# A change to a kernel

A Trainium2 kernel in raw Bass. Each change is traced through the code before it is run; then its result is given, and at the end why.

## The inputs

From the reference program:

~~~python
D_MODEL = 1024
BATCH = 1
SEQ = 256
DEPTH = 1
CHUNK = 64
MEM_LEN = 256
CONV_DIM = D_MODEL
CONV_WIDTH = 3
SB_HEADS = 16
SB_HEAD_DIM = 64
SB_DIM = SB_HEADS * SB_HEAD_DIM
SB_BLOCK = 128
X_HEADS = 4
X_HEAD_DIM = 256
X_DIM = X_HEADS * X_HEAD_DIM
N_BRANCH = 3
D_FF = 4 * D_MODEL
EPS = 1e-6
IN_SPLITS = [CONV_DIM, CONV_DIM, CONV_DIM, SB_DIM, SB_DIM, SB_DIM, X_DIM, N_BRANCH * D_MODEL]
IN_COLS = int(sum(IN_SPLITS))
DEPTH_2 = 2
FOX_HEADS = 8
FOX_HEAD_DIM = 64
FOX_WIDTH = FOX_HEADS * FOX_HEAD_DIM
RET_HEADS = 4
RET_HEAD_DIM = 128
RET_WIDTH = RET_HEADS * RET_HEAD_DIM
MIX_WIDTH = FOX_WIDTH + RET_WIDTH
IN_COLS_2 = 3 * FOX_WIDTH + FOX_HEADS + 4 * RET_WIDTH
D_FF_2 = 4 * D_MODEL
Q_BLOCK = 128
RET_CHUNK = 128
ROPE_BASE = 10000.0
LN_EPS = 1e-5
GN_EPS = 1e-5
DEEPNORM_ALPHA = (2 * DEPTH_2) ** 0.25
DEEPNORM_BETA = (8 * DEPTH_2) ** -0.25
_drawn_inputs = setup_inputs
def setup_inputs(seed=0):
    out = dict(first_inputs(seed))
    for name, value in second_inputs(seed + 1).items():
        if name != "x":
            out[name + "_2"] = value
    return out
def setup_inputs(seed=0):
    import zlib
    import numpy as np
    out = dict(_drawn_inputs(seed))
    spreads = {}
    factors = {'g_mix': 2.689,
     'g_mem': 8.0,
     'q_norm_g': 8.0,
     'k_norm_g': 8.0,
     'g_mlp': 3.034,
     'ret_gn_g_2': 8.0}
    for name, (base, spread) in spreads.items():
        noise = np.random.default_rng([zlib.crc32(name.encode()), seed]).standard_normal(out[name].shape)
        drawn = base * np.exp(spread * noise) if base else spread * noise
        out[name] = __import__('jax').numpy.asarray(drawn.astype(out[name].dtype))
    for name, factor in factors.items():
        out[name] = (out[name] * factor).astype(out[name].dtype)
    return out
~~~

## The kernel

This version passes the check below. Parts that the changes do not touch are left out, as marked.

~~~python
import numpy as np
import concourse.bass as bass
from concourse import mybir
from contextlib import ExitStack
F32 = mybir.dt.float32
F32R = mybir.dt.float32r
ALU = mybir.AluOpType
ACT = mybir.ActivationFunctionType
AX = mybir.AxisListType
P = 128
D = 1024
T = 256
# ... lines 13 to 15 left out
LAYERS = 2
EPS_RMS, EPS_LN, EPS_GN = 1e-6, 1e-5, 1e-5
ALPHA = (2 * LAYERS) ** 0.25
# ... lines 19 to 27 left out
HALVES2 = 50
# ... lines 29 to 34 left out
N_MLP, N_END, N_LN = 0, 1, 2
C_ID, C_PAST, C_KEEP, C_ONE, CONSTS1 = 0, 128, 256, 384, 640
C_COS, C_SIN, C_DECAY, C_CAUSAL, CONSTS2 = 0, 128, 384, 1408, 1792
class Steps:
# ... lines 39 to 43 left out
    def settle(self):
        self.eng.wait_ge(self.sem, self.base + self.n)
def build(nc, mem_t, x_t, x, w1, w2, rows1, rows2, rows3, par1, par2, con1, con2, turns, out):
    with ExitStack() as ctx:
        def sb(name, shape, dt=F32):
            return ctx.enter_context(nc.sbuf_tensor(name, shape, dt))
        def sem(name):
            return ctx.enter_context(nc.semaphore(name))
# ... lines 52 to 88 left out
        X = B2[:, :, :].rearrange("p a t -> p (a t)").rearrange("p (m n) -> p m n", m=2)
# ... lines 90 to 92 left out
        ln_rows = [B[:, :, :].rearrange("p a t -> p (a t)").rearrange("p (r n) -> p r n", r=2)
                   for B in (B3, B1)]
        stats = rs[:, 0, 0:64].rearrange("p (m n) -> p m n", m=2)
# ... lines 96 to 114 left out
        decay = con[:, C_DECAY:C_DECAY + 4 * T].rearrange("p (h n) -> p h n", h=4)
        causal = con[:, C_CAUSAL:C_CAUSAL + 384]
        gate_rows = soft[0:FOX_HEADS, 0, 0:T]
        gate_tmp = soft[0:FOX_HEADS, 1, 0:T]
        decays = rs[:, :, :].rearrange("p a t -> p (a t)")[0:FOX_HEADS, 256:512]
        bias = B6[:, :, :].rearrange("p h (t k) -> p h t k", t=2)
        sb_pt = B7[:, 0:3, :].rearrange("p a t -> p (a t)").rearrange("p (h n) -> p h n", h=2)
        fl = spb[:, 0, :, :]
        fpt = spb[:, 1, :, :]
        gps = ctx.enter_context(nc.psum_tensor("gps", [P, 4, 512], F32))
        aps = ctx.enter_context(nc.psum_tensor("aps", [P, 4, 512], F32))
        raw_loaded = [sem("raw_loaded0"), sem("raw_loaded1")]
        x_piece = [sem(f"x_piece{i}") for i in range(4)]
        w_piece = [sem(f"w_piece{i}") for i in range(8)]
# ... lines 129 to 135 stand in the diff
            hd_sq hd_var hd_log hd_r hd_z hd_tr hd_out up_low
            cx_s cx_max cx_exp cx_p cx_t cx_pt cx_o cx_oe ox_hi ox_lo
            mg mg_tr mg_hi mg_lo ffn_relu ffn_sq ffn_hi hidden
            wf_hi_ready wf_lo_ready f_mm f_top f_gate
            f_sp f_decay f_out f_in0 f_in1 fx_s fx_l fx_max fx_e fx_p fx_t fx_pt fx_o fx_ohi fx_oe
            rt_x rt_tr rt_c rg_sig rg_t rn_s rn_m rn_o gn_v gn_log gn_r gn_n gn_y gn_tr gn_hi gn_lo""".split()
        s = {n: sem(n) for n in names}
        block = ctx.enter_context(nc.Block())
        heads_ends = (MK + 1, MK + 3, XQ + 1, XQ + 3)
        heads = sqh
        hd_sum, hd_v, hd_tmp, hd_r0 = (small[:, i, 8:12] for i in range(4))
        hd_a, hd_r = small[:, 2, 12:16], small[:, 3, 12:16]
        def heads_bank(n, j):
            return aps[:, j if n < 3 else 2 + j, :]
        def acc(m, cp):
            return aps[:, 2 * m + cp, :]
        def wo_acc(m, cp):
            return gps[:, ((1, 2), (3, 0))[m][cp], :]
        def chunk(buf, m, j):
            return buf[:, m, 512 * j:512 * (j + 1)]
# ... lines 156 to 163 left out
        def ahead(n):
            return n % 2 == 0 or n == 2 * LAYERS - 1
        def aheads(n):
            return 2 * sum(ahead(i) for i in range(n))
        def residuals(n):
            return 4 * (N_LN + n) - aheads(n)
# ... lines 170 to 195 left out
        @block.sync
        def _(sp):
# ... lines 198 to 202 left out
            for k in range(KT):
                c = slice(k % 4 * 512, k % 4 * 512 + 512)
                sp.dma_start(raw[:, raw_slot(k // 4), c], w1[k // 4][:, c]).then_inc(w_piece[k], 16)
            sp.dma_start(cst[:, :], con1).then_inc(s["cst_loaded"], 16)
            for k in range(4):
                c = slice(k * 512, k * 512 + 512)
# ... lines 209 to 214 left out
            for k in range(4):
                c = slice(k * 512, k * 512 + 512)
# ... lines 217 to 233 left out
            sp.dma_start(X, x.rearrange("(m p) d -> p m d", p=P)).then_inc(s["x_loaded"], 16)
            def load_main(first, last):
                with sp.Fori(first, last) as i:
# ... lines 237 to 246 left out
            for ly in range(LAYERS):
                h0 = ly * HALVES2 + HALVES1
                def load_pair(i):
                    for a in range(2):
                        load(h0, 2 * i + a, w2[ly * HALVES2 + 2 * i + a])
                def load_rows(i):
                    sp.dma_start(ln_rows[i].rearrange("p r n -> p (r n)"),
# ... lines 254 to 269 left out
                load(h0, LFFN, w2[ly * HALVES2 + LFFN])
                sp.wait_ge(s["rn_o"], 2 * ly + 2)
                load_rows(0)
                load(h0, LFFN + 1, w2[ly * HALVES2 + LFFN + 1])
                sp.wait_ge(s["gn_lo"], 2 * ly + 2)
                load_rows(1)
                if ly + 1 < LAYERS:
                    sp.dma_start(lpar[:, :], par2[ly + 1]).then_inc(s["lpar_loaded"], 16)
                load_pair(10)
                load_pair(11)
                with sp.Fori(12, HALVES2 // 2) as i:
                    for a in range(2):
                        sp.wait_ge(s["lo_ready"], i * 2 + (h0 + a - 1))
                        sp.dma_start(raw[:, a, :], w2[i * 2 + (ly * HALVES2 + a)])\
                          .then_inc(raw_loaded[a], 16)
                if ly + 1 < LAYERS:
                    for a in range(2):
                        load(h0 + HALVES2, LFV + a, w2[(ly + 1) * HALVES2 + a])
            for m in range(2):
                for j in range(2):
                    sp.wait_ge(s["t_z"], 4 * (N_LN + 2 * LAYERS - 2) + 2 * m + j + 1)
                    sp.dma_start(out[m * P:(m + 1) * P, 512 * j:512 * (j + 1)], chunk(X, m, j))\
                      .then_inc(s["out_stored"], 16)
            sp.wait_ge(s["out_stored"], 64)
        @block.scalar
        def _(act):
            st = Steps(act, s["act_step"])
            def split(h0, l, start=False):
                act.wait_ge(raw_loaded[raw_slot(l)], raw_count(h0, l))
                if not start:
                    act.wait_ge(s["gemm_done"], h0 + (l - 3))
                act.activation(w_hi[:, ring(l), :], raw[:, raw_slot(l), :], ACT.Copy)\
                   .then_inc(s["hi_ready"], 1)
            def split_gates(n):
                act.wait_ge(s["lpar_loaded"], 16 * (n + 1))
                act.activation(wf_hi, lpar[:, W_F:PARAMS2], ACT.Copy).then_inc(s["wf_hi_ready"], 1)
            def bank(l, ringsize=3):
                return gps[:, l % ringsize, :]
            def two(ap):
                return ap.rearrange("p (a t) -> p a t", a=2)
            def evac(dst, src, done, scale=1.0):
                act.wait_ge(s["gemm_done"], done)
                act.activation(dst, src, ACT.Copy, scale=scale).then_inc(s["evac"], 1)
            def rsqrt_start(v, tmp, r0, done):
                st.mark(act.activation(tmp, v, ACT.Ln))
                st.settle()
                act.activation(r0, tmp, ACT.Exp, scale=-0.5).then_inc(done, 1)
# ... lines 317 to 322 left out
            def rms_hi(i, q, nbuf, hi):
                act.wait_ge(s["nt"], i * 4 + (q + 1))
                act.activation(hi[:, 2 * q:2 * q + 2, :], nbuf[:, 2 * q:2 * q + 2, 0:T], ACT.Copy)\
                   .then_inc(s["nhi"], 1)
            def turn_hi(n, i, hi):
                m, j = i // 2, i % 2
                act.wait_ge(s["t_tr"], 4 * n + i + 1)
                act.activation(operand(hi, m, j), four(turned(m, j)), ACT.Copy)\
                   .then_inc(s["nhi"], 1)
            def root_start(i, m):
                act.wait_ge(s["t_var"], 2 * i + m + 1)
                st.mark(act.activation(stats[:, m, 18:19], stats[:, m, 14:15], ACT.Ln))
                st.settle()
                act.activation(stats[:, m, 15:16], stats[:, m, 18:19], ACT.Exp, scale=-0.5)\
                   .then_inc(s["t_log"], 1)
            def mlp_norm():
                def squared(m, j):
                    act.wait_ge(s["resid"], 2 * m + j + 1)
                    act.activation(dump[:, j, :], chunk(X, m, j), ACT.Square, scale=1.0 / 32,
                                   accum_out=stats[:, m, 20 + j:21 + j]).then_inc(s["t_sq"], 1)
                squared(0, 0)
                squared(0, 1)
                root_start(0, 0)
                turn_hi(N_MLP, 0, R_hi)
                squared(1, 0)
                squared(1, 1)
                root_start(0, 1)
                turn_hi(N_MLP, 1, R_hi)
# ... lines 351 to 358 stand in the diff
                        if m == 0:
                            split(*amid)
                        turn_hi(N_LN + n, 2 * m + 1, hi)
            def up_low(h, l, uu, a):
                act.wait_ge(s["gemm_done"], h + (l + 1))
                act.wait_ge(s["ffn_sq"], uu - 1)
                for nt in range(2):
                    act.activation(staged[:, a, nt * T:(nt + 1) * T], wide_bank(a, nt)[:, T:2 * T], ACT.Copy)\
                       .then_inc(s["up_low"], 1)
            def up(uu, par_, a):
                act.wait_ge(s["ffn_sq"], uu + 1)
                t0 = 4 * par_ + 2 * a
                act.activation(Q_hi[:, t0:t0 + 2, :], two(hid_s[:, a, :]), ACT.Copy)\
                   .then_inc(s["ffn_hi"], 1)
            def up_relu(h0, l0, ub, m):
                act.wait_ge(s["gemm_done"], h0 + (l0 + m + 1))
# ... lines 375 to 377 left out
            def up_hi(n, ub, m):
                act.wait_ge(s["up_tr"], 2 * n + m + 1)
                act.activation(Q_hi[:, 0:4, m * P:(m + 1) * P], four(turned(0, m)), ACT.Copy)\
                   .then_inc(s["ffn_hi"], 1)
            def ffn(h0, l0, n):
# ... lines 383 to 404 left out
                for a in range(2):
                    up_low(h0, l0 + 26 + a, ub + (14 + a), a)
                    if n < LAYERS:
                        split(h0, l0 + 30 + a)
                    up(ub + (14 + a), 1, a)
                    if n == LAYERS:
                        split(h0, l0 + 30 + a)
                if n < LAYERS:
# ... lines 413 to 415 left out
            def sb_out(i):
                act.wait_ge(s["sb_o"], i + 1)
                act.activation(Q_hi[:, i, :], gps[:, 3, 0:T], ACT.Copy).then_inc(s["sb_ohi"], 1)
            def sb_full(i):
# ... lines 420 to 423 left out
                act.activation(b[:, :, 128:256], aps[:, 0:2, 128:256], ACT.Copy).then_inc(s["sb_full"], 1)
            def sb_logs(i):
# ... lines 426 to 430 left out
                st.settle()
                st.mark(act.activation(soft[:, :, :], soft[:, :, :], ACT.Exp, scale=-1.0))
                st.settle()
# ... lines 434 to 438 left out
            def sb_copy(i):
# ... lines 440 to 442 left out
                act.activation(sb_pt, aps[:, 2:4, 0:384], ACT.Copy).then_inc(s["sb_pt"], 1)
# ... lines 444 to 454 left out
            def cx_out(h):
                act.wait_ge(s["cx_o"], h + 1)
                act.activation(ox[:, 2 * h:2 * h + 2, :], two(aps[:, 2, :]), ACT.Copy)\
                   .then_inc(s["cx_oe"], 1)
            def cx_copy(h):
# ... lines 460 to 462 left out
                act.activation(xpt, aps[:, 3, :], ACT.Copy).then_inc(s["cx_pt"], 1)
            def cx_exp(h):
# ... lines 465 to 467 left out
                for t in range(2):
                    act.activation(xp[:, t, :], aps[:, h % 2, t * T:(t + 1) * T], ACT.Exp,
                                   bias=small[:, 1, 2 * h + t:2 * h + t + 1], scale=1.0 / 16,
# ... lines 471 to 475 left out
            def front_piece(k):
                c = slice(k % 4 * 512, k % 4 * 512 + 512)
                if k % 2 == 0:
                    act.wait_ge(x_piece[k // 2], 16)
                act.activation(Q_hi[:, k, :], B6[:, k, :], ACT.Identity, scale=par[:, G_MIX + k:G_MIX + k + 1])\
# ... lines 481 to 484 left out
                act.activation(w_hi[:, k // 4, c], raw[:, k // 4, c], ACT.Copy)\
                   .then_inc(s["hi_ready" if k % 4 == 3 else "front_hi"], 1)
            def values_out(j):
                for m in range(2):
                    act.wait_ge(s["gemm_done"], 2 * j + 2)
                    act.activation(chunk(vs, m, j), gps[:, 2 * j + m, :], ACT.Identity,
                                   scale=small[:, 3, 2 + m:3 + m]).then_inc(s["evac"], 1)
# ... lines 492 to 494 left out
            for k in range(4):
                c = slice(k * 512, k * 512 + 512)
# ... lines 497 to 500 left out
                act.activation(w_hi[:, ring(2), c], raw[:, raw_slot(2), c], ACT.Copy)\
# ... lines 502 to 521 left out
            for h in range(SQK, FFN1):
# ... lines 523 to 529 left out
                elif h < CC:
                    act.wait_ge(s["gemm_done"], h + 1)
                    for nt in range(2):
                        act.activation(qk_tile(h, nt), qk_bank(h, nt)[:, T:2 * T], ACT.Copy,
                                       scale=(0.125, 1.0)[h % 2]).then_inc(s["qk_low"], 1)
# ... lines 535 to 551 left out
                elif h < XQ:
                    if (h - MV) % 2:
                        for m in range(2):
                            evac(chunk(vx, m, (h - MV) // 2), bank(h - 1 + m), h + 1)
                elif h < WO1:
                    if (h - 36) % 4 == 1:
                        for m in range(2):
                            act.wait_ge(s["gemm_done"], h + 1)
# ... lines 560 to 566 left out
                if h in (GATED["conv"] + 4, WO1):
                    for m in range(2):
                        j = int(h == WO1)
                        act.wait_ge(s["mg_tr"], 2 * j + m + 1)
                        act.activation(operand(Q_hi, m, j), four(merged_turned(m, j)), ACT.Copy)\
# ... lines 572 to 602 left out
                if CV0 <= h < CV0 + 4:
                    i = h - CV0
                    act.wait_ge(s["gemm_done"], XQ)
                    act.wait_ge(s["conv_y"], i + 1)
                    act.activation(R_hi[:, 2 * i:2 * i + 2, :], y[:, 2 * i:2 * i + 2, :], ACT.Copy)\
# ... lines 608 to 617 left out
                if h == GATED["x"] - 1:
                    act.wait_ge(s["gemm_done"], h + 1)
                    act.wait_ge(s["cx_oe"], X_HEADS)
                    for i in range(4):
                        act.activation(Q_hi[:, 2 * i:2 * i + 2, :], ox[:, 2 * i:2 * i + 2, :], ACT.Copy)\
# ... lines 623 to 630 left out
            for ly in range(LAYERS):
                h0 = ly * HALVES2 + HALVES1
                p = 2 * ly
                g0 = h0 - p
                def fox_softplus():
                    act.wait_ge(s["f_gate"], ly + 1)
                    st.mark(act.activation(gate_tmp, gate_rows, ACT.Abs))
                    st.settle()
                    st.mark(act.activation(gate_tmp, gate_tmp, ACT.Exp, scale=-1.0))
                    st.settle()
                    act.activation(gate_tmp, gate_tmp, ACT.Ln, bias=one_col[0:FOX_HEADS, :]).then_inc(s["f_sp"], 1)
                def fox_out(c):
                    act.wait_ge(s["fx_o"], ly * 4 + c + 1)
                    act.activation(Q_hi[:, c, :], gps[:, 3, 0:T], ACT.Copy).then_inc(s["fx_ohi"], 1)
                def fox_copy(c):
                    act.wait_ge(s["fx_t"], ly * 4 + c + 1)
                    act.activation(fpt, aps[:, 2:4, 0:384], ACT.Copy).then_inc(s["fx_pt"], 1)
# ... lines 648 to 656 left out
                def rotated_out(r):
                    act.wait_ge(s["rt_tr"], ly * 4 + r + 1)
                    act.activation((rq if r < 2 else rk)[:, :, (r % 2) * P:(r % 2 + 1) * P],
                                   four(rotated(r)), ACT.Copy).then_inc(s["rt_c"], 1)
                for l in range(LWO):
# ... lines 662 to 665 left out
                    elif l in (LFQ, LFQ2):
                        evac(fq[:, 0:2, :] if l == LFQ else fq[:, 2:4, :], two(ps), done, scale=0.125)
# ... lines 668 to 672 left out
                    elif l == LRG + 1:
                        for m in range(2):
                            act.wait_ge(s["gemm_done"], done)
# ... lines 676 to 679 left out
                    if l == LFV + 1:
# ... lines 681 to 683 left out
                        split(g0, p + l + 4)
# ... lines 685 to 693 left out
                    if l <= LRV and l != LFV + 1:
                        split(g0, p + l + 4)
# ... lines 696 to 699 left out
                split(g0, p + LWO + 3)
                for m in range(2):
# ... lines 702 to 704 left out
                    st.settle()
                    act.activation(gs[:, 36:40], gs[:, 52:56], ACT.Exp, scale=-0.5).then_inc(s["gn_log"], 1)
                for m in range(2):
                    gs = gn_stats[:, m, :]
                    act.wait_ge(s["gn_r"], ly * 2 + m + 1)
                    for h in range(RET_HEADS):
                        c = slice(h * P, (h + 1) * P)
                        ins = act.activation(ro[:, m, c], retention_out(m)[:, c], ACT.Identity,
                                             scale=gs[:, 44 + h:45 + h], bias=gs[:, 48 + h:49 + h])
                    ins.then_inc(s["gn_n"], 1)
                split(g0, p + LFFN)
                for m in range(2):
                    act.wait_ge(s["gn_tr"], ly * 2 + m + 1)
                    act.activation(operand(Q_hi, m, 1), four(retention_turned(m)), ACT.Copy)\
                       .then_inc(s["gn_hi"], 1)
                split(g0, p + LFFN + 1)
                layer_norm(ly * 2, R_hi, (g0, p + LFFN + 2))
                ffn(g0, p + LFFN, ly + 1)
                if ly + 1 < LAYERS:
# ... lines 724 to 730 stand in the diff
            def split(h0, l):
                dve.wait_ge(s["hi_ready"], h0 + (l + 1))
                dve.tensor_tensor(w_lo[:, ring(l), :], raw[:, raw_slot(l), :],
                                  w_hi[:, ring(l), :].bitcast(F32), ALU.subtract)\
                   .then_inc(s["lo_ready"], 1)
            def split_gates(n):
                dve.wait_ge(s["wf_hi_ready"], n + 1)
                dve.tensor_tensor(wf_lo, lpar[:, W_F:PARAMS2], wf_hi.bitcast(F32), ALU.subtract)\
                   .then_inc(s["wf_lo_ready"], 1)
            def two(ap):
                return ap.rearrange("p (a t) -> p a t", a=2)
            def newton(v, r0, a, r, done):
                st.mark(dve.scalar_tensor_tensor(a, v, -0.5, r0, ALU.mult, ALU.mult))
                st.settle()
                st.mark(dve.tensor_tensor(a, a, r0, ALU.mult))
                st.settle()
                ins = dve.scalar_tensor_tensor(r, a, 1.5, r0, ALU.add, ALU.mult)
                if done is None:
                    st.mark(ins)
                    st.settle()
                else:
                    ins.then_inc(done, 1)
            def square_sums(squared):
                dve.wait_ge(s["nsq"], squared)
                st.mark(dve.tensor_tensor(B5[:, 0:4, :], B5[:, 0:4, :], B5[:, 4:8, :], ALU.add))
                st.settle()
                dve.tensor_tensor(B5[:, 0:2, :], B5[:, 0:2, :], B5[:, 2:4, :], ALU.add)\
# ... lines 758 to 762 left out
            def rms_var(i):
                dve.wait_ge(s["nsum"], i + 1)
                dve.tensor_scalar(rs[:, 2, :], aps[:, 3, 0:T], 1.0 / D, EPS_RMS, ALU.mult, ALU.add)\
                   .then_inc(s["nvar"], 1)
                dve.wait_ge(s["nvar"], i + 1)
            def rms_tile(q, src, nbuf, g):
                for k in (2 * q, 2 * q + 1):
                    ins = dve.scalar_tensor_tensor(nbuf[:, k, 0:T], src[:, k, :], g[:, k:k + 1],
                                                   rs[:, 2, :], ALU.mult, ALU.mult)
                ins.then_inc(s["nt"], 1)
            def rms_lo(i, q, nbuf, hi, lo):
                dve.wait_ge(s["nhi"], i * 4 + (q + 1))
                dve.tensor_tensor(lo[:, 2 * q:2 * q + 2, :], nbuf[:, 2 * q:2 * q + 2, 0:T],
                                  hi[:, 2 * q:2 * q + 2, :].bitcast(F32), ALU.subtract)\
# ... lines 777 to 779 left out
            def root(i, m):
                v, r0, a, r = (stats[:, m, c:c + 1] for c in (14, 15, 16, 17))
                dve.wait_ge(s["t_log"], 2 * i + m + 1)
                newton(v, r0, a, r, None)
            def turn_lo(n, i, hi, lo):
                m, j = i // 2, i % 2
                dve.wait_ge(s["nhi"], 4 * (n + 2) + i + 1)
                dve.tensor_tensor(operand(lo, m, j), four(turned(m, j)),
                                  operand(hi, m, j).bitcast(F32), ALU.subtract)\
                   .then_inc(s["nlo"], 1)
            def residual(m, j, out, scale):
                t = chunk(X, m, j)
                if scale is None:
                    ins = dve.tensor_tensor(t, t, out, ALU.add)
                else:
                    ins = dve.scalar_tensor_tensor(t, t, scale, out, ALU.mult, ALU.add)
                ins.then_inc(s["resid"], 1)
            def sum_done(n, m, j, last):
                if m == 0:
                    dve.wait_ge(s["acc_ready"], 2 * n + j + 1)
                else:
                    dve.wait_ge(s["gemm_done"], last - 1 + j)
            def mlp_norm(last):
                def added(m, j):
                    sum_done(N_MLP, m, j, last)
                    residual(m, j, acc(m, j), None)
                def rooted(m):
                    dve.wait_ge(s["t_sq"], 2 * m + 2)
                    st.settle()
                    dve.tensor_scalar(stats[:, m, 14:15], stats[:, m, 20:21], stats[:, m, 21:22],
                                      EPS_RMS, ALU.add, ALU.add).then_inc(s["t_var"], 1)
                    dve.wait_ge(s["t_var"], m + 1)
                    root(0, m)
                def scaled_chunk(m, j):
                    dve.scalar_tensor_tensor(chunk(scaled, m, j), chunk(X, m, j), stats[:, m, 17:18],
                                             g_mlp[:, 512 * j:512 * (j + 1)], ALU.mult, ALU.mult)\
                       .then_inc(s["t_z"], 1)
# ... lines 817 to 832 left out
            def residual_ahead(n, out, products):
                dve.wait_ge(s["gemm_done"], products)
                for j in range(2):
                    dve.scalar_tensor_tensor(out(1, j), chunk(X, 1, j), ALPHA, out(1, j), ALU.mult, ALU.add)\
                       .then_inc(s["summed"], 1)
            def layer_norm(n, out, hi, lo, last, amid=None):
                i = N_LN + n
                g_row, b_row = ln_rows[n % 2][:, 0, :], ln_rows[n % 2][:, 1, :]
                def summed(m, j):
                    return out(m, j) if m and ahead(n) else chunk(X, m, j)
                def added(m, j):
                    sum_done(i, m, j, last)
                    if not (m and ahead(n)):
                        residual(m, j, out(m, j), ALPHA)
                        dve.wait_ge(s["resid"], residuals(n) + 2 * m + j + 1)
                    st.mark(dve.bn_stats(stats[:, m, 6 * j:6 * j + 6], summed(m, j)))
                def centred(m, j):
                    t = chunk(X, m, j)
                    st.mark(dve.scalar_tensor_tensor(t, summed(m, j), stats[:, m, 12:13],
                                                     g_row[:, 512 * j:512 * (j + 1)],
                                                     ALU.subtract, ALU.mult))
                def finished(m, j):
                    t = chunk(X, m, j)
                    dve.scalar_tensor_tensor(t, t, stats[:, m, 17:18], b_row[:, 512 * j:512 * (j + 1)],
                                             ALU.mult, ALU.add).then_inc(s["t_z"], 1)
                def rooted(m):
                    st.settle()
                    st.mark(dve.bn_aggr(stats[:, m, 12:14], stats[:, m, 0:12]))
                    st.settle()
                    dve.tensor_scalar(stats[:, m, 14:15], stats[:, m, 13:14], EPS_LN, None, ALU.add)\
                       .then_inc(s["t_var"], 1)
                    centred(m, 0)
                    dve.wait_ge(s["t_var"], 2 * (1 + n) + m + 1)
                    root(1 + n, m)
# ... lines 867 to 874 stand in the diff
                added(0, 1)
                rooted(0)
                added(1, 0)
                if hi is not None:
                    turn_lo(i, 0, hi, lo)
                added(1, 1)
                rooted(1)
                if hi is not None:
                    turn_lo(i, 2, hi, lo)
                    split(*amid)
                    turn_lo(i, 3, hi, lo)
            def up(n, uu, a):
                for nt in range(2):
                    t = staged[:, a, nt * T:(nt + 1) * T]
                    dve.wait_ge(s["up_low"], 2 * uu + (nt - 3 - 4 * n))
                    ins = dve.tensor_tensor(t, t, wide_bank(a, nt)[:, 0:T], ALU.add)
                ins.then_inc(s["ffn_relu"], 1)
                dve.wait_ge(s["ffn_relu"], uu + 1)
                dve.scalar_tensor_tensor(hid_s[:, a, :], staged[:, a, :], 0.0, staged[:, a, :], ALU.max, ALU.mult)\
                   .then_inc(s["ffn_sq"], 1)
            def up_lo_part(uu, par_, a):
                t0 = 4 * par_ + 2 * a
                dve.wait_ge(s["ffn_hi"], uu + 1)
                dve.tensor_tensor(Q_lo[:, t0:t0 + 2, :], two(hid_s[:, a, :]),
                                  Q_hi[:, t0:t0 + 2, :].bitcast(F32), ALU.subtract)\
                   .then_inc(s["hidden"], 1)
            def up_square(ub, m):
                dve.wait_ge(s["ffn_relu"], ub + m + 1)
                dve.tensor_tensor(hid_s[:, m, :], staged[:, m, :], staged[:, m, :], ALU.mult)\
                   .then_inc(s["ffn_sq"], 1)
            def up_lo(ub, m):
                dve.wait_ge(s["ffn_hi"], ub + m + 1)
                t = Q_lo[:, 0:4, m * P:(m + 1) * P]
                dve.tensor_tensor(t, four(turned(0, m)),
                                  Q_hi[:, 0:4, m * P:(m + 1) * P].bitcast(F32), ALU.subtract)\
                   .then_inc(s["hidden"], 1)
            def ffn(h0, l0, n):
# ... lines 912 to 933 left out
                for a in range(2):
                    up(n, ub + (14 + a), a)
                    if n < LAYERS:
                        split(h0, l0 + 30 + a)
                    up_lo_part(ub + (14 + a), 1, a)
                    if n == LAYERS:
                        split(h0, l0 + 30 + a)
                if n == LAYERS:
                    residual_ahead(2 * n - 1, acc, h0 + (l0 + 26))
                if n < LAYERS:
# ... lines 944 to 946 left out
            def sb_out(i):
                dve.wait_ge(s["sb_ohi"], i + 1)
                dve.tensor_tensor(Q_lo[:, i, :], gps[:, 3, 0:T], Q_hi[:, i, :].bitcast(F32),
                                  ALU.subtract).then_inc(s["sb_olo"], 1)
            def sb_masked(i):
# ... lines 952 to 956 left out
                dve.tensor_tensor(b[:, :, 0:3:2, :], z[:, :, 0:3:2, :],
                                  past.unsqueeze(1).unsqueeze(1).to_broadcast([P, 2, 2, P]), ALU.add)\
                   .then_inc(s["sb_past"], 1)
            def sb_arg(i):
                b = spb[:, i % 2, :, :]
                dve.wait_ge(s["sb_sp"], i + 1)
                dve.scalar_tensor_tensor(soft[:, :, :], b, 0.0, soft[:, :, :], ALU.max, ALU.add)\
                   .then_inc(s["sb_sum"], 1)
                dve.wait_ge(s["sb_sum"], i + 1)
                for hh in range(2):
                    ins = dve.tensor_tensor_scan(soft[:, hh, ::-1], keep[:, ::-1], soft[:, hh, ::-1], 0.0,
                                                 ALU.mult, ALU.add)
                ins.then_inc(s["sb_suffix"], 1)
                dve.wait_ge(s["sb_suffix"], i + 1)
                dve.tensor_tensor(b, b, soft[:, :, :], ALU.subtract).then_inc(s["sb_arg"], 1)
            def head_var(n):
                dve.wait_ge(s["hd_sq"], n + 1)
                dve.tensor_scalar(hd_v, hd_sum, 1.0 / 256, EPS_RMS, ALU.mult, ALU.add).then_inc(s["hd_var"], 1)
            def head_scale(n):
# ... lines 976 to 979 left out
                for m in range(2):
                    for a in range(2):
                        c = 2 * m + a
                        t = heads[:, m, a * T:(a + 1) * T]
                        ins = dve.tensor_scalar(t, t, hd_r[:, c:c + 1], None, ALU.mult)
                ins.then_inc(s["hd_z"], 1)
            def head_gain(n):
# ... lines 987 to 990 left out
                for j in range(2):
                    dve.tensor_scalar(dst[:, 2 * p:2 * p + 2, j, :], two(heads_bank(n, j)),
                                      par[:, g + j:g + j + 1], None, ALU.mult).then_inc(s["hd_out"], 1)
            def cx_max(h):
                dve.wait_ge(s["cx_s"], h + 1)
                st.mark(dve.tensor_reduce(small[:, 0, 2 * h:2 * h + 2], two(aps[:, h % 2, :]),
                                          AX.X, ALU.max))
                st.settle()
                dve.tensor_scalar(small[:, 1, 2 * h:2 * h + 2], small[:, 0, 2 * h:2 * h + 2],
                                  -1.0 / 16, None, ALU.mult).then_inc(s["cx_max"], 1)
            def cx_scale(h):
                dve.wait_ge(s["cx_exp"], 2 * h + 2)
                st.mark(dve.reciprocal(small[:, 3, 2 * h:2 * h + 2], small[:, 2, 2 * h:2 * h + 2]))
                st.settle()
                for t in range(2):
                    ins = dve.tensor_scalar(xp[:, t, :], xp[:, t, :],
                                            small[:, 3, 2 * h + t:2 * h + t + 1], None, ALU.mult)
                ins.then_inc(s["cx_p"], 1)
            def front_piece(k):
                c = slice(k % 4 * 512, k % 4 * 512 + 512)
                dve.wait_ge(s["front_g"], k + 1)
                dve.scalar_tensor_tensor(Q_lo[:, k, :], B6[:, k, :], par[:, G_MIX + k:G_MIX + k + 1],
                                         Q_hi[:, k, :].bitcast(F32), ALU.mult, ALU.subtract)\
# ... lines 1014 to 1018 left out
                dve.tensor_tensor(w_lo[:, k // 4, c], raw[:, k // 4, c], w_hi[:, k // 4, c].bitcast(F32),
                                  ALU.subtract).then_inc(s["lo_ready" if k % 4 == 3 else "front_lo"], 1)
# ... lines 1021 to 1025 left out
            for k in range(4):
                c = slice(k * 512, k * 512 + 512)
# ... lines 1028 to 1031 left out
                dve.tensor_tensor(w_lo[:, ring(2), c], raw[:, raw_slot(2), c], w_hi[:, ring(2), c].bitcast(F32),
                                  ALU.subtract).then_inc(s["lo_ready" if k == 3 else "front_lo"], 1)
# ... lines 1034 to 1037 left out
            dve.tensor_scalar(small[:, 0, 0:2], aps[:, 2, 0:2], 1.0 / D, EPS_RMS, ALU.mult, ALU.add)\
# ... lines 1039 to 1043 left out
            def scaled_half(i):
                dst, factor = ((qs, 0.125), (ks, 1.0))[i]
                h = SQK + i
                dve.wait_ge(s["gemm_done"], h + 1)
                dve.scalar_tensor_tensor(dst[:, 0:2, :], two(gps[:, h % 3, :]), factor, rows(2, 2),
                                         ALU.mult, ALU.mult).then_inc(s["qk_scaled"], 1)
# ... lines 1050 to 1067 left out
            for h in range(SQK, FFN1):
                def scores_sum():
                    for nt in range(2):
                        dve.wait_ge(s["qk_low"], 2 * (h - SQK - 2) + nt + 1)
                        dve.scalar_tensor_tensor(qk_tile(h, nt), qk_bank(h, nt)[:, 0:T], (0.125, 1.0)[h % 2],
                                                 qk_tile(h, nt), ALU.mult, ALU.add).then_inc(s["qk_wide"], 1)
# ... lines 1074 to 1088 left out
                if CH <= h < MK:
# ... lines 1090 to 1093 left out
                    if h < CB:
                        t = u[:, 2 * i:2 * i + 2, 2:T + 2]
                        dve.wait_ge(s["pads"], 1)
                        dve.tensor_tensor(t, t, sg, ALU.mult).then_inc(s["staged_free"], 1)
                        dve.wait_ge(s["staged_free"], staged_n)
                        for tap in (2, 1, 0):
                            for k in (2 * i, 2 * i + 1):
                                wc = par[:, CONVW + 8 * tap + k:CONVW + 8 * tap + k + 1]
                                if tap == 2:
                                    ins = dve.tensor_scalar(y[:, k, :], u[:, k, 2:T + 2], wc, None, ALU.mult)
                                else:
                                    ins = dve.scalar_tensor_tensor(y[:, k, :], u[:, k, tap:T + tap], wc,
                                                                   y[:, k, :], ALU.mult, ALU.add)
                            st.mark(ins)
                            st.settle()
                    else:
                        t = y[:, 2 * i:2 * i + 2, :]
                        dve.tensor_tensor(t, t, sg, ALU.mult).then_inc(s["staged_free"], 1)
                elif 36 <= h < WO1 and (h - 36) % 4 == 3:
                    for m in range(2):
                        dve.wait_ge(s["evac"], h + m)
                        t = chunk(merged, m, (h - 36) // 4 % 2)
                        sg, gg = staged[:, m, :], gate[:, m, :]
                        staged_n += 1
                        if h < GATED["x"]:
                            dve.tensor_tensor(t, sg, gg, ALU.mult).then_inc(s["staged_free"], 1)
                        else:
                            st.mark(dve.tensor_tensor(sg, sg, gg, ALU.mult))
                            st.settle()
                            dve.tensor_tensor(t, t, sg, ALU.add).then_inc(s["staged_free"], 1)
# ... lines 1124 to 1126 left out
                if h in (GATED["conv"] + 4, WO1):
                    for m in range(2):
                        j = int(h == WO1)
                        dve.wait_ge(s["mg_hi"], 2 * j + m + 1)
                        dve.tensor_tensor(operand(Q_lo, m, j), four(merged_turned(m, j)),
                                          operand(Q_hi, m, j).bitcast(F32), ALU.subtract)\
# ... lines 1133 to 1149 left out
                if CV0 <= h < CV0 + 4:
# ... lines 1151 to 1155 left out
                    dve.tensor_tensor(R_lo[:, 2 * i:2 * i + 2, :], y[:, 2 * i:2 * i + 2, :],
                                      R_hi[:, 2 * i:2 * i + 2, :].bitcast(F32), ALU.subtract)\
# ... lines 1158 to 1162 left out
                if h == GATED["x"] - 1:
                    for i in range(4):
                        dve.wait_ge(s["ox_hi"], i + 1)
                        dve.tensor_tensor(Q_lo[:, 2 * i:2 * i + 2, :], ox[:, 2 * i:2 * i + 2, :],
                                          Q_hi[:, 2 * i:2 * i + 2, :].bitcast(F32), ALU.subtract)\
# ... lines 1168 to 1175 left out
            def ended(m, j):
                sum_done(N_END, m, j, HALVES1)
                residual(m, j, acc(m, j), None)
# ... lines 1179 to 1188 left out
            for ly in range(LAYERS):
                h0 = ly * HALVES2 + HALVES1
                p = 2 * ly
                g0 = h0 - p
                e0 = ly * EVACS2 + EVACS1
                def gate_sum():
                    dve.wait_ge(s["f_top"], ly + 1)
                    dve.tensor_tensor(gate_rows, gps[PARAMS2 - W_F:GATE_ROWS, 3, 0:T], gate_rows, ALU.add)\
                       .then_inc(s["f_gate"], 1)
                def fox_decays():
                    dve.wait_ge(s["f_sp"], ly + 1)
                    st.mark(dve.scalar_tensor_tensor(gate_tmp, gate_rows, 0.0, gate_tmp, ALU.min, ALU.subtract))
                    st.settle()
                    dve.tensor_tensor_scan(decays, one_col[0:FOX_HEADS, :].to_broadcast([FOX_HEADS, T]),
                                           gate_tmp, 0.0, ALU.mult, ALU.subtract).then_inc(s["f_decay"], 1)
                def fox_max(c):
# ... lines 1205 to 1209 left out
                    heads = slice(2 * c, 2 * c + 2)
                    scores = aps[:, 0:2, 0:384].rearrange("p h (t k) -> p h t k", t=3)
                    masked = fl.rearrange("p h (t k) -> p h t k", t=3)
                    st.mark(dve.tensor_tensor(masked[:, :, 0:2, :], scores[:, :, 0:2, :],
                                              bias[:, heads, 0:1, :].to_broadcast([P, 2, 2, P]), ALU.add))
                    st.mark(dve.tensor_tensor(masked[:, :, 2, :], scores[:, :, 2, :], bias[:, heads, 1, :], ALU.add))
                    st.settle()
                    diagonal = masked[:, :, 0:3:2, :]
                    block_mask = causal[:, 0:P].unsqueeze(1).unsqueeze(1).to_broadcast([P, 2, 2, P])
                    dve.tensor_tensor(diagonal, diagonal, block_mask, ALU.add).then_inc(s["fx_l"], 1)
                    dve.wait_ge(s["fx_l"], ly * 4 + c + 1)
                    top = small[:, 3, 4 * c:4 * c + 4]
                    dve.tensor_reduce(top[:, 0:3:2], fl[:, :, 0:128], AX.X, ALU.max)
                    st.mark(dve.tensor_reduce(top[:, 1:4:2], fl[:, :, 128:384], AX.X, ALU.max))
                    st.settle()
                    dve.tensor_scalar(small[:, 1, 4 * c:4 * c + 4], top, -1.0, None, ALU.mult)\
                       .then_inc(s["fx_max"], 1)
                def fox_scale(c):
# ... lines 1228 to 1230 left out
                    st.settle()
                    first, second = blocks(r)
                    dve.tensor_tensor(fl[:, :, 0:128], fl[:, :, 0:128], first.to_broadcast([P, 2, P]), ALU.mult)
                    dve.tensor_tensor(fl[:, :, 128:384], fl[:, :, 128:384], second.to_broadcast([P, 2, T]),
                                      ALU.mult).then_inc(s["fx_p"], 1)
                def fox_out(c):
                    dve.wait_ge(s["fx_ohi"], ly * 4 + (c + 1))
                    dve.tensor_tensor(Q_lo[:, c, :], gps[:, 3, 0:T], Q_hi[:, c, :].bitcast(F32),
                                      ALU.subtract).then_inc(s["fx_oe"], 1)
                def rotate(u):
# ... lines 1241 to 1244 left out
                    for d in range(2):
                        st.mark(dve.tensor_tensor(rott[:, :, d, :], x[:, :, 1 - d, :],
                                                  sin_b[:, u % 2, d, :].unsqueeze(1).to_broadcast([P, 4, 64]), ALU.mult))
                    st.settle()
                    st.mark(dve.tensor_tensor(x, x, cos_b[:, u % 2, :].unsqueeze(1).unsqueeze(1)
                                              .to_broadcast([P, 4, 2, 64]), ALU.mult))
                    st.settle()
                    dve.tensor_tensor(x, x, rott, ALU.add).then_inc(s["rt_x"], 1)
                def retention_mask(h):
                    sc = (aps[:, 0, :], aps[:, 1, :], gps[:, 1, :], gps[:, 3, :])[h]
                    dve.wait_ge(s["rn_s"], ly * 4 + h + 1)
                    dve.tensor_tensor(inner[:, h, 0:256], sc[:, 0:256], decay[:, h, :], ALU.mult)
                    ins = dve.tensor_tensor(inner[:, h, 256:384], sc[:, 256:384], decay[:, h, 0:128], ALU.mult)
                    if h % 2:
                        ins.then_inc(s["rn_m"], 1)
                def gated(m):
                    dve.wait_ge(s["rg_sig"], ly * 2 + m + 1)
                    dve.tensor_tensor(rg[:, m, :], gps[:, (LRG + 2 + m) % 3, :], rsig[:, m, :], ALU.mult)\
                       .then_inc(s["rg_t"], 1)
                def scaled_gate(m):
                    dve.wait_ge(s["rg_t"], ly * 2 + m + 1)
                    st.mark(dve.tensor_tensor(rg[:, m, :], rg[:, m, :], gn_row, ALU.mult))
                for l in range(LWO):
                    if l == LFV + 1:
                        gate_sum()
                        split(g0, p + l + 4)
# ... lines 1271 to 1287 left out
                    if l <= LRV and l != LFV + 1:
                        split(g0, p + l + 4)
# ... lines 1290 to 1293 left out
                def gn_moments(m):
# ... lines 1295 to 1299 left out
                    st.settle()
# ... lines 1301 to 1303 left out
                    st.settle()
                    dve.tensor_scalar(gs[:, 32:36], gs[:, 25:32:2], EPS_GN, None, ALU.add).then_inc(s["gn_v"], 1)
# ... lines 1306 to 1312 left out
                def gn_gated(m):
                    dve.wait_ge(s["gn_n"], ly * 2 + m + 1)
                    dve.tensor_tensor(ro[:, m, :], ro[:, m, :], rg[:, m, :], ALU.mult).then_inc(s["gn_y"], 1)
                def gn_lo(m):
                    dve.wait_ge(s["gn_hi"], ly * 2 + m + 1)
                    dve.tensor_tensor(operand(Q_lo, m, 1), four(retention_turned(m)),
                                      operand(Q_hi, m, 1).bitcast(F32), ALU.subtract).then_inc(s["gn_lo"], 1)
# ... lines 1320 to 1339 left out
        def _(pe):
# ... lines 1341 to 1360 left out
            def rows_first(h0, l, bank_, op_hi, op_lo, split_count=None):
# ... lines 1362 to 1367 left out
                ins.then_inc(s["gemm_done"], 1)
# ... lines 1369 to 1378 left out
            def rows_wide(h0, l, a):
# ... lines 1380 to 1385 left out
                ins.then_inc(s["gemm_done"], 1)
            def scores_wide(h):
# ... lines 1388 to 1401 left out
                ins.then_inc(s["gemm_done"], 1)
# ... lines 1403 to 1423 left out
            def tokens_half(h0, l, g, banks, op_hi, op_lo, second_free=None, freed="evac"):
# ... lines 1425 to 1428 left out
                tokens_part(l, gps[:, banks[1], :], 1, g, op_hi, op_lo, start=(g == 0), stop=(g == 1))\
                    .then_inc(s["gemm_done"], 1)
            def turn(n, i, src, ready, count):
# ... lines 1432 to 1436 left out
                ins.then_inc(s["t_tr"], 1)
# ... lines 1438 to 1443 left out
            def tokens_after_norm(h0, l, n, banks, op_hi, op_lo, src, ready, count):
                for m in range(2):
                    for g in range(2):
# ... lines 1447 to 1452 left out
                        if m == 1:
                            ins.then_inc(s["gemm_done"], 1)
# ... lines 1455 to 1459 left out
            def ffn(h0, l0, n, src, ready, count, after):
# ... lines 1461 to 1465 left out
                def down(h, l, par_, uu, first=False, pause=False):
                    pe.wait_ge(s["hidden"], uu)
                    for a in range(2):
# ... lines 1469 to 1472 left out
                        ins.then_inc(s["gemm_done"], 1)
                def last_down(l, par_, uu):
                    pe.wait_ge(s["hidden"], uu)
                    for m in range(2):
                        for a in range(2):
# ... lines 1478 to 1480 left out
                            ins.then_inc(s["acc_ready" if m == 0 else "gemm_done"], 1)
# ... lines 1482 to 1504 left out
                for m in range(2):
                    if m:
                        pe.wait_ge(s["summed"], aheads(2 * n - 1) + 2)
                    for par_ in range(2):
                        pe.wait_ge(s["hidden"], ub + 14 + 2 * par_)
                        for a in range(2):
# ... lines 1511 to 1514 left out
                            if m:
                                ins.then_inc(s["gemm_done"], 1)
# ... lines 1517 to 1593 left out
            def front_half(g):
# ... lines 1595 to 1613 left out
                ins.then_inc(s["gemm_done"], 1)
# ... lines 1615 to 1638 left out
            third_half(1).then_inc(s["gemm_done"], 1)
# ... lines 1640 to 1646 left out
            for h in range(3, FFN1):
# ... lines 1648 to 1690 left out
                elif h < WO1 + 2:
                    pe.wait_ge(s["lo_ready"], h + 1)
                    for m in range(2):
                        ins = tokens_part(h, acc(m, h - WO1), m, 0, Q_hi, Q_lo, start=True,
                                          hi_ready=(s["mg_lo"], m + 1))
                        if m == 1:
                            ins.then_inc(s["gemm_done"], 1)
                        if h == WO1:
                            turn_merged(1, m)
                elif h == WO1 + 2:
                    for m in range(2):
                        for a in range(2):
# ... lines 1703 to 1706 left out
                            ins.then_inc(s["acc_ready" if m == 0 else "gemm_done"], 1)
# ... lines 1708 to 1735 left out
            for ly in range(LAYERS):
# ... lines 1737 to 1739 left out
                g0 = h0 - p
# ... lines 1741 to 1794 left out
                def w_out():
# ... lines 1796 to 1809 left out
                    tokens_part(p + LWO, wo_acc(1, 0), 1, 0, Q_hi, Q_lo, start=True, stop=True)\
                        .then_inc(s["gemm_done"], 1)
# ... lines 1812 to 1814 left out
                    tokens_part(p + LWO + 1, wo_acc(1, 1), 1, 0, Q_hi, Q_lo, start=True, stop=True)\
                        .then_inc(s["gemm_done"], 1)
                    turn_retention(1)
                    for m in range(2):
                        if m:
                            pe.wait_ge(s["summed"], aheads(2 * ly) + 2)
                        for a in range(2):
# ... lines 1822 to 1827 left out
                            ins.then_inc(s["acc_ready" if m == 0 else "gemm_done"], 1)
# ... lines 1829 to 1886 left out
def shape_constants():
# ... lines 1888 to 1905 left out
    block = np.where(i[None, :] <= i[:, None], 0.0, -3.0e38)
# ... lines 1907 to 1909 left out
def kernel(**inputs):
# ... lines 1911 to 1931 left out
    g0, g1, g2 = (win[:, i * D:(i + 1) * D] for i in (7, 8, 9))
# ... lines 1933 to 1939 left out
    for ly in range(LAYERS):
# ... lines 1941 to 1955 left out
        for ly in range(LAYERS)])
# ... lines 1957 to 1970 left out
~~~

## The check

Each version is built for the chip and then run in the instruction-level simulator with its race detector on. The run must end, and the outputs must be finite and agree with the reference within bounds. A version can fail by a data race, a semaphore race, a deadlock, NaN or inf, wrong values, a read of memory that it has not written, or a refusal by the build. The simulator fills memory that was never written with NaN and refuses most reads of bytes that still belong to an earlier tile.

## Change 1, to the kernel above

~~~diff
--- before.py
+++ after.py
@@ -129,7 +129,7 @@
         names = """qk_low qk_wide zeros front_xlo qk_scaled front_g front_hi front_lo vs_var vs_log vs_scale mem_loaded x_loaded par_loaded cst_loaded con_loaded lpar_loaded out_stored
             hi_ready lo_ready gemm_done evac act_step dve_step pads
             nsq nsum nvar nlog nrow nt nhi nlo resid acc_ready sqsum rows_loaded gn_row_loaded
-            t_sq t_var t_log t_z t_tr summed
+            t_sq t_var t_log t_z t_tr summed t_copied t_minus t_centred
             up_tr
             staged_free conv_y cv_hi cv_lo
             sb_z sb_past sb_full sb_sp sb_sum sb_suffix sb_arg sb_e sb_t sb_pt sb_o sb_ohi sb_olo
@@ -351,8 +351,13 @@
                 split(0, FFN1 + 2)
                 turn_hi(N_MLP, 2, R_hi)
                 turn_hi(N_MLP, 3, R_hi)
-            def layer_norm(n, hi, amid=None):
+            def last_copied(products):
+                act.wait_ge(s["gemm_done"], products)
+                act.activation(chunk(X, 1, 1), acc(1, 1), ACT.Copy).then_inc(s["t_copied"], 1)
+            def layer_norm(n, hi, amid=None, last=None):
                 for m in range(2):
+                    if m and hi is None:
+                        last_copied(last)
                     root_start(1 + n, m)
                     if hi is not None:
                         turn_hi(N_LN + n, 2 * m, hi)
@@ -724,7 +729,16 @@
                     layer_norm(ly * 2 + 1, H_hi, (g0, p + HALVES2 + LFQ))
                     split(g0, p + HALVES2 + LFK)
                 else:
-                    layer_norm(ly * 2 + 1, None)
+                    layer_norm(ly * 2 + 1, None, last=h0 + HALVES2)
+        @block.gpsimd
+        def _(pool):
+            n = 2 * LAYERS - 1
+            t = chunk(X, 1, 1)
+            pool.wait_ge(s["t_copied"], 1)
+            pool.wait_ge(s["t_var"], 2 * (1 + n) + 2)
+            pool.tensor_scalar(t, t, stats[:, 1, 12:13], None, ALU.subtract).then_inc(s["t_minus"], 1)
+            pool.wait_ge(s["t_minus"], 1)
+            pool.tensor_tensor(t, t, ln_rows[n % 2][:, 0, 512:1024], ALU.mult).then_inc(s["t_centred"], 1)
         @block.vector
         def _(dve):
             st = Steps(dve, s["dve_step"])
@@ -867,8 +881,11 @@
                     finished(m, 0)
                     if m and hi is not None:
                         turn_lo(i, 1, hi, lo)
-                    centred(m, 1)
-                    st.settle()
+                    if m and hi is None:
+                        dve.wait_ge(s["t_centred"], 1)
+                    else:
+                        centred(m, 1)
+                        st.settle()
                     finished(m, 1)
                 dve.wait_ge(s["rows_loaded"], 16 * (n + 2))
                 added(0, 0)
~~~

### Trace

1. Hunks in order.
   - Names: adds semaphores `t_copied`, `t_minus`, `t_centred`.
   - ScalarE: adds `last_copied(products)`, which waits on `gemm_done`, reads `acc(1, 1)` and writes `chunk(X, 1, 1)`. `layer_norm` gains `last` and calls it at m = 1 when `hi is None`.
   - ScalarE call: the final norm passes `last=h0 + HALVES2`.
   - GpSimd: a new block of two instructions on `chunk(X, 1, 1)`, reading `stats[:, 1, 12:13]` and `ln_rows[n % 2][:, 0, 512:1024]`.
   - VectorE: in `rooted(1)` of the final norm, `centred(1, 1)` and its `st.settle()` give way to a wait on `t_centred`.

2. Numbers. `LAYERS` is 2, so the final norm has n = 3 and i = `N_LN + n` = 5. `ahead(3)` holds because `n == 2 * LAYERS - 1`. Hence `summed(1, j)` is `out(1, j)`. `residual_ahead(2 * n - 1, acc, ...)` with n = 2 names norm 3 and `acc`, so the sum sits in `acc(1, 1)`, which is `aps[:, 2 * m + cp, :]` = `aps[:, 3, :]`: 512 fp32 columns, one full PSUM bank, all 128 partitions.

3. Does the ScalarE copy see finished sums? The wait value is h0 + 50 with h0 = 50 + `HALVES1`, so `HALVES1` + 100. That is the count after the second layer's last half. VectorE's own wait is `last - 1 + j`, with j = 1 for `acc(1, 1)`. The VectorE call that supplies `last` is left out, but both name the last product of this layer. The printed `if m: ins.then_inc(s["gemm_done"], 1)` inside `for a in range(2)` puts column half 1 last. The data is complete at the copy.

4. Is the copy's write of `chunk(X, 1, 1)` safe against older reads? The old X(1,1) is read by `residual_ahead`, which increments `summed`. PE executes `pe.wait_ge(s["summed"], aheads(2 * n - 1) + 2)` before the m = 1 products. The last `gemm_done` increment follows that wait, so the old read has ended. In the final norm `added(1, 1)` skips `residual`, and no printed VectorE line reads X(1,1) again before `finished(1, 1)`. This write is ordered.

5. GpSimd operands. `t_var` grows by 2 in `mlp_norm` and by 2 in each of four norms, so it ends at 10; the wait is `2 * (1 + n) + 2` = 10, met only by the final m = 1 increment. `bn_aggr` is settled before the `tensor_scalar` carrying that increment, so the mean in column 12 has been written. The gain row was waited for by VectorE through `rows_loaded` at 16 * 5 = 80, ahead of `t_var`, so the order carries over. X, stats and B1 are SBUF, so the rule in the Trainium skill, page "PSUM — Partial Sum Buffer", that GpSimd cannot touch PSUM is kept. The second GpSimd instruction waits for `t_minus`, so its read of the first result is ordered.

6. The removed `st.settle()`. It ordered `centred(1, 1)` before `finished(1, 1)`; now `dve.wait_ge(s["t_centred"], 1)` does. The factor in column 17 comes from `newton(..., None)`, which marks and settles its final write. The store of X(1,1) still waits for the final `t_z`. Nothing is lost here.

7. Can the waits form a cycle? ScalarE waits for `gemm_done`, then takes `root_start(4, 1)` and its `t_var` wait. VectorE produces `t_var` without needing `t_copied`. GpSimd needs `t_copied` and `t_var`; VectorE then needs `t_log` and `t_centred`. Each producer precedes its consumer. Each new semaphore has one increment and one wait value, 1, so no ambiguous wait arises.

8. Which other engine uses bank 3 of `aps` during the copy? VectorE runs `added(1, 1)`: `sum_done(5, 1, 1, last)`, then `dve.bn_stats(stats[:, 1, 6:12], out(1, 1))`, a full read of the same bank and quadrants. ScalarE waits on `gemm_done` only. VectorE's wait is also `gemm_done`. Does another line order them?
   - From VectorE to ScalarE: before the copy, ScalarE has passed `root_start(4, 0)`, which waits `t_var` >= 9. That increment comes in `rooted(0)`, before `added(1, 0)` and `added(1, 1)`. The wait for 10, which follows `bn_stats(1, 1)`, stands in `root_start(4, 1)`, after `last_copied`.
   - From ScalarE to VectorE: `t_copied` is awaited by GpSimd alone. VectorE meets its effect only at `t_centred`, after `bn_stats`. `t_log` 10 also comes after `bn_stats`.
   No line orders the two reads.

9. Do they meet in time? With m = 0 finished, VectorE stands at `added(1, 1)` waiting for the last product, while ScalarE waits in `last_copied` for the same event. If VectorE has drained its m = 0 work by then, both start on the same increment, each streaming 512 columns. If not, the overlap depends on how far VectorE has progressed. Either way the pair lacks an ordering edge.

10. Is a pair of reads harmful? Neither writes the bank, so an ordinary byte-level hazard rule would accept it. The Trainium skill, page "PSUM — Partial Sum Buffer", states that two engines on one bank and quadrant at once raise `PSUM_COLLISION`, a ScalarE read with a VectorE read included, and that colliding readers mostly get wrong data. The check counts a PSUM bank conflict as a data race. Whether its detector covers read against read cannot be settled from the printed lines; sites such as `sb_out` and `turn_lo` are ordered by data anyway.

11. Remaining places. `centred(1, 0)` reads `aps[:, 2, :]`, a different bank from the copy. ScalarE's `stats` columns 15 and 18 are disjoint from GpSimd's column 12. Whether another GpSimd block exists in left-out lines is not visible.

12. Weighing. Values, counts, SBUF ordering and operand legality come out sound. The one fault is the unordered ScalarE copy and VectorE `bn_stats` on bank 3 of `aps`, both released by the same `gemm_done` value. The forecast is a PSUM bank conflict there; a pass remains possible if the detector ignores concurrent reads.

Verdict before the run: it fails with a data race (chance of passing: 40 in 100).

### Result

The version failed with a data race.

~~~text
PsumBankConflict: PSUM bank conflict (core 0): Activation READ(aps) and the earlier DVE READ(aps) both use PSUM bank 7, partitions 0-31, and nothing orders them: the earlier instruction is DVE instruction #960 and engine Activation is only synchronized with DVE instructions through #951.
Prior Instruction I-3625 : DVE BNStats wait:S[gemm_done]>=196 out=[dt.float32@rs_set+38:[[768, 128], [1, 6]]] in=[dt.float32@aps_set+1536:[[2048, 128], [1, 512]]]  update:S[dve_step]++1
Current Instruction I-1860 : ACT Activation wait:S[gemm_done]>=196 out=[dt.float32@B2_set+1536:[[2048, 128], [1, 512]]] in=[dt.float32@aps_set+1536:[[2048, 128], [1, 512]], 0, 1, 0] func=ActivationFunctionType.Copy  update:S[t_copied]++1
~~~

## Trying a fix

Step 8 found this. ScalarE's copy (I-1860) and VectorE's `bn_stats` #960 (I-3625) both wait for `gemm_done` 196 and read bank 7, `aps[:, 3, :]`; ScalarE knows VectorE only through #951. The copy needs `t_var` 10, already awaited inside `root_start(4, 1)`, so it belongs after that call.

~~~diff
--- before.py
+++ after.py
@@ -357,7 +357,7 @@
             def layer_norm(n, hi, amid=None, last=None):
                 for m in range(2):
+                    root_start(1 + n, m)
                     if m and hi is None:
                         last_copied(last)
-                    root_start(1 + n, m)
                     if hi is not None:
                         turn_hi(N_LN + n, 2 * m, hi)
~~~

The wait for `t_var` 10 follows the settled `bn_stats` and `bn_aggr`, so the copy comes after every VectorE read of bank 7; `centred(1, 0)` reads only bank 6. No count changes. VectorE needs `t_log`, now issued before the copy, and then `t_centred`, so no cycle forms. The remaining risk is a fault in the GpSimd instructions or their operands that the conflict hid; the printed order makes that unlikely. Chance of passing: 91 in 100.

The patched version passed the check.

The pass confirms that `t_var` 10, awaited in `root_start(4, 1)` before the copy, orders `bn_stats` ahead of it; on a chip the patched version was not run. The patch cures the fault. GpSimd still centres `chunk(X, 1, 1)`, but the copy gives up its chance to run beside the end of the statistics, and it now also follows ScalarE's two root instructions. The order needs only the wait for `t_var` 10: a copy placed between that wait and the two root instructions would be ordered too.

## Why change 1 failed

The deciding rule is in the message and in the Trainium skill, page "PSUM — Partial Sum Buffer": two engines on one bank and quadrant must be ordered, reads included. Before the change `bn_stats` was safe because VectorE alone read the finished bank.

A chip would be harmed if the reads overlap, which one shared release makes possible (not run): that page measures `PSUM_COLLISION` and mostly wrong data for this read pair.

The trace in hindsight. Step 8 decided it: it took both `gemm_done` waits, placed `t_var` 9 before `bn_stats` and `t_var` 10 after the copy, and showed that `t_copied` goes to GpSimd alone.

The result settles the doubt in steps 10 and 12: the checker does refuse two unordered reads of a bank. It also settles the guess in step 3, where VectorE's `last` is left out: both instructions wait for 196. The overlap in time discussed in step 9 was not measured. The pass of the patched version bears out the sound findings of steps 4 to 7.

To carry over. When a change gives a second engine a read of a finished PSUM bank in quadrants that another engine reads, look for a semaphore, or a chain of them, that orders the two readers; a shared wait on the producing matmul does not order them, and read against read still conflicts.
